# A change to a kernel

A Trainium2 kernel in Tile. Each change is traced through the code before it is run; then its result is given, and at the end why.

## The inputs

From the reference program:

~~~python
D_MODEL = 1024
BATCH = 1
SEQ = 256
DEPTH = 2
N_MIXERS = 2
N_HEADS = 16
HEAD_DIM = D_MODEL // N_HEADS
MOBA_BLOCK = 256
MOBA_TOPK = 3
Q_CHUNK = 32
ROPE_THETA = 10000.0
CONV_WIDTH = 3
D_FF = 2816
RMS_EPS = 1e-6
NEG_INF = -1e30
N_CONV_LAYERS = (DEPTH + 1) // 2
N_ATTN_LAYERS = DEPTH // 2
kernel_name = "hybrid_shortconv_moba_convffn"
_drawn_inputs = setup_inputs
def setup_inputs(seed: int = 0) -> dict:
    key = jax.random.key(seed)
    ks = jax.random.split(key, 16)
    D = D_MODEL
    f32 = jnp.float32
    def nrm(k, shape, scale):
        return jax.random.normal(k, shape, dtype=f32) * scale
    return {
        "x": nrm(ks[0], (BATCH, SEQ, D), 1.0),
        "mix_norm": 1.0 + nrm(ks[1], (DEPTH, D), 0.02),
        "sc_w_in": nrm(ks[2], (N_CONV_LAYERS, D, 3 * D), D ** -0.5),
        "sc_w_conv": nrm(ks[3], (N_CONV_LAYERS, CONV_WIDTH, D), CONV_WIDTH ** -0.5),
        "sc_w_out": nrm(ks[4], (N_CONV_LAYERS, D, D), D ** -0.5),
        "moba_w_qkv": nrm(ks[5], (N_ATTN_LAYERS, D, 3 * D), D ** -0.5),
        "moba_w_o": nrm(ks[6], (N_ATTN_LAYERS, D, D), D ** -0.5),
        "ffn_norm": 1.0 + nrm(ks[7], (DEPTH, D), 0.02),
        "ffn_w_up": nrm(ks[8], (DEPTH, D, 2 * D_FF), D ** -0.5),
        "ffn_w_conv": nrm(ks[9], (DEPTH, CONV_WIDTH, 2 * D_FF), CONV_WIDTH ** -0.5),
        "ffn_w_down": nrm(ks[10], (DEPTH, D_FF, D), D_FF ** -0.5),
        "final_norm": 1.0 + nrm(ks[11], (D,), 0.02),
    }
def setup_inputs(seed=0):
    import zlib
    import numpy as np
    out = dict(_drawn_inputs(seed))
    spreads = {}
    factors = {'ffn_norm': 3.469, 'final_norm': 2.827}
    for name, (base, spread) in spreads.items():
        noise = np.random.default_rng([zlib.crc32(name.encode()), seed]).standard_normal(out[name].shape)
        drawn = base * np.exp(spread * noise) if base else spread * noise
        out[name] = __import__('jax').numpy.asarray(drawn.astype(out[name].dtype))
    for name, factor in factors.items():
        out[name] = (out[name] * factor).astype(out[name].dtype)
    return out
~~~

## The kernel

This version passes the check below.

~~~python
from contextlib import ExitStack
import numpy as np
import concourse.bass as bass
import concourse.tile as tile
from concourse import mybir
from concourse._compat import with_exitstack
F32 = mybir.dt.float32
F32R = mybir.dt.float32r
AF = mybir.ActivationFunctionType
ALU = mybir.AluOpType
P = 128
D = 1024
T = 256
DFF = 2816
NH = 16
HD = 64
ND = D // P
NF = DFF // P
EPS = 1e-6
NEG = -1e30
U = 1024
U0 = 3 * 2 * P
LAG_MIX = 3
LAG_FFN = 4
NG = 5
LOADS = 4
SPLITS = 6
NBIG = 14
NT = 10
NPS = 7
WARM = 13
def weight_plan():
    plan = [("first", q) for q in range(4)]
    for j in range(ND):
        if j:
            plan += [("in", 0, 1, j), ("in", 0, 2, j), ("in", 0, 0, j)]
        if j >= LAG_MIX:
            plan.append(("out", 0, j - LAG_MIX))
    plan += [("out", 0, j) for j in range(ND - LAG_MIX, ND)]
    for layer in range(2):
        if layer == 1:
            plan += [("v", h, c) for h in range(2) for c in range(4)]
            for p in range(ND):
                plan += [("q", p), ("k", p)]
            plan += [("o", p) for p in range(ND)]
        for j in range(NF):
            plan += [("up", layer, 0, j), ("up", layer, 1, j)]
            if j >= LAG_FFN:
                plan.append(("down", layer, j - LAG_FFN))
        plan += [("down", layer, j) for j in range(NF - LAG_FFN, NF)]
    return plan
PLAN = weight_plan()
INDEX = {k: i for i, k in enumerate(PLAN)}
NU = len(PLAN)
WIDTH = [U0 if k[0] == "first" else U for k in PLAN]
CHUNKS = [[0], [1], [2], [3], [4]]
while CHUNKS[-1][-1] + 1 < NU:
    _s = CHUNKS[-1][-1] + 1
    CHUNKS.append(list(range(_s, min(_s + 2, NU))))
CHUNK_OF = {u: (c, sum(WIDTH[v] for v in us if v < u)) for c, us in enumerate(CHUNKS) for u in us}
CHUNK_WIDTH = [sum(WIDTH[u] for u in us) for us in CHUNKS]
CHUNK_START = [P * sum(CHUNK_WIDTH[:c]) for c in range(len(CHUNKS))]
class InOrder:
    def __init__(self, tc, engine):
        self.tc, self.engine, self.last = tc, engine, None
    def __getattr__(self, name):
        f = getattr(self.engine, name)
        def call(*args, **kw):
            r = f(*args, **kw)
            if self.last is not None:
                self.tc.add_manual_dep(
                    r.ins,
                    self.last.name,
                    mybir.DependencyInfo(
                        mybir.DependencyClass.NoSync, mybir.DependencyReason.DATA
                    ),
                    reason="issue order",
                )
            self.last = r.ins
            return r
        return call
@with_exitstack
def trunk(ctx: ExitStack, tc: tile.TileContext, x, wall, gains, small, ropes, masks, out):
    nc = tc.nc
    V, S, G, E = (InOrder(tc, e) for e in (nc.vector, nc.scalar, nc.gpsimd, nc.tensor))
    cp = ctx.enter_context(tc.tile_pool(name="cp", bufs=1))
    wp = ctx.enter_context(tc.tile_pool(name="wp", bufs=LOADS))
    ap_ = ctx.enter_context(tc.tile_pool(name="act", bufs=2))
    pp = ctx.enter_context(tc.tile_pool(name="pp", bufs=4, space=bass.MemoryType.PSUM))
    xt = [cp.tile([P, 2, T], F32, name=f"xt{i}") for i in range(4)]
    gn_c = cp.tile([P, NG * ND], F32, name="gn_c")
    sm = cp.tile([P, 3 * ND + 2 * 3 * 2 * NF], F32, name="sm")
    rope_c = cp.tile([P, 4, T], F32, name="rope_c")
    mk = cp.tile([P, P + T + 2], F32, name="mk")
    ones = cp.tile([P, P], F32, name="ones")
    def gain(i, m):
        return gn_c[:, i * ND + m : i * ND + m + 1]
    def mix_tap(t, j):
        o = t * ND + j
        return sm[:, o : o + 1]
    def ffn_tap(layer, t, half, j):
        o = 3 * ND + ((layer * 3 + t) * 2 + half) * NF + j
        return sm[:, o : o + 1]
    state = {"dma": 0, "split": 0}
    raw, hi, lo = {}, {}, {}
    def load_chunk():
        c = state["dma"]
        state["dma"] += 1
        w = CHUNK_WIDTH[c]
        raw[c] = wp.tile([P, w], F32, name=f"raw{c}", tag="raw", bufs=LOADS)
        s = CHUNK_START[c]
        nc.sync.dma_start(raw[c], wall[s : s + P * w].rearrange("(p f) -> p f", p=P))
    def split_next():
        u = state["split"]
        if u >= NU:
            return
        state["split"] += 1
        c, o = CHUNK_OF[u]
        while state["dma"] <= min(c + LOADS - 1, len(CHUNKS) - 1):
            load_chunk()
        w = WIDTH[u]
        src = raw[c][:, o : o + w]
        hi[u] = wp.tile([P, w], F32R, name=f"hi{u}", tag="hi", bufs=SPLITS)
        lo[u] = wp.tile([P, w], F32R, name=f"lo{u}", tag="lo", bufs=SPLITS)
        S.activation(hi[u], src, AF.Copy)
        V.tensor_sub(lo[u], src, hi[u].bitcast(F32))
    def unit(key):
        u = INDEX[key]
        while state["split"] <= u:
            split_next()
        return hi[u], lo[u]
    tasks = []
    def spawn(*gens):
        tasks.extend(gens)
    def slot(splits=1):
        for _ in range(splits):
            split_next()
        for g in sorted(tasks, key=lambda g: g.__name__ != "rotate"):
            if next(g, StopIteration) is StopIteration:
                tasks.remove(g)
    def bank(name, tag="b"):
        return pp.tile([P, 2, T], F32, name=name, tag=tag, bufs=4)
    class Norm:
        def __init__(self):
            self.xh, self.xl, self.acc = [None] * ND, [None] * ND, None
    def xslice(m):
        return xt[m // 2][:, m % 2, :]
    def square(i, pair, nm, engine=None):
        sq = ap_.tile([P, 2, T], F32, name=f"sq{i}_{pair}", tag="big", bufs=NBIG)
        if engine is None:
            S.activation(sq, xt[pair], AF.Square)
        else:
            engine.tensor_mul(sq, xt[pair], xt[pair])
        if pair == 0:
            nm.acc = sq
        else:
            acc = ap_.tile([P, 2, T], F32, name=f"acc{i}_{pair}", tag="big", bufs=NBIG)
            G.tensor_add(acc, nm.acc, sq)
            nm.acc = acc
    def scaled(i, pair, nm):
        for m in (2 * pair, 2 * pair + 1):
            xh = ap_.tile([P, T], F32R, name=f"xh{i}_{m}", tag=f"xh{m}", bufs=1)
            xl = ap_.tile([P, T], F32R, name=f"xl{i}_{m}", tag=f"xl{m}", bufs=1)
            S.activation(xh, xslice(m), AF.Copy, scale=gain(i, m))
            V.scalar_tensor_tensor(
                xl, xslice(m), gain(i, m), xh.bitcast(F32), op0=ALU.mult, op1=ALU.subtract
            )
            nm.xh[m], nm.xl[m] = xh, xl
    def prep(i, pair, nm):
        scaled(i, pair, nm)
        if pair:
            square(i, pair - 1, nm)
        if pair == 3:
            square(i, pair, nm)
            split_next()
            split_next()
    def table(func):
        t = ap_.tile([P, 1], F32, name="table", tag="table", bufs=1)
        S.activation(t, ones[:, 0:1], func)
    def finish_norm(i, nm, squared=False, cols=False, tag="b"):
        ps = bank(f"ss{i}", tag=tag)
        total = half_tile(f"total{i}")
        G.tensor_add(total, nm.acc[:, 0, :], nm.acc[:, 1, :])
        E.matmul(ps[:, 0, :], ones, total, start=True, stop=True)
        if cols:
            for t in range(2):
                E.matmul(
                    ps[:, 1, t : t + 1],
                    total[:, t * P : (t + 1) * P],
                    ones[:, 0:1],
                    start=False,
                    stop=True,
                    skip_group_check=True,
                )
        n = T + 2 if cols else T
        rms = ap_.tile([P, T + 2], F32, name=f"rms{i}", tag="rms", bufs=1)
        ss = ps.rearrange("p a t -> p (a t)")[:, :n]
        mean = ap_.tile([P, T + 2], F32, name=f"mean{i}", tag="mean", bufs=1)
        V.tensor_scalar(mean[:, :n], ss, 1.0 / D, EPS, op0=ALU.mult, op1=ALU.add)
        S.activation(rms[:, :n], mean[:, :n], AF.Sqrt)
        nm.r = ap_.tile([P, T + 2], F32, name=f"rstd{i}", tag="rstd", bufs=2)
        V.reciprocal(nm.r[:, :n], rms[:, :n])
        if squared:
            nm.r2 = ap_.tile([P, T], F32, name=f"rstd2{i}", tag="rstd2", bufs=1)
            V.tensor_mul(nm.r2, nm.r[:, :T], nm.r[:, :T])
    def passes(dst, w, a, start, stop):
        wh, wl = w
        ah, al = a
        kw = {"skip_group_check": True}
        E.matmul(dst, wh, ah, start=start, stop=False, **kw)
        E.matmul(dst, wh, al, start=False, stop=False, **kw)
        E.matmul(dst, wl, ah, start=False, stop=stop, **kw)
    def project(dst, w, nm, ks=range(ND), start=True):
        wh, wl = w
        for k in ks:
            s = slice(k * P, (k + 1) * P)
            passes(
                dst, (wh[:, s], wl[:, s]), (nm.xh[k], nm.xl[k]), start=start and k == 0, stop=k == ND - 1
            )
    class Accum:
        def __init__(self, name):
            self.b = [bank(f"{name}{i}", tag="a") for i in range(4)]
        def add(self, key, a, first, last, ms=range(ND)):
            wh, wl = unit(key)
            for m in ms:
                s = slice(m * P, (m + 1) * P)
                passes(
                    self.b[m // 2][:, m % 2, :],
                    (wh[:, s], wl[:, s]),
                    a,
                    start=first and m % 2 == 0,
                    stop=last,
                )
        def finish(self, keys, parts, then):
            for pair in range(4):
                for m in (2 * pair, 2 * pair + 1):
                    for n, (key, a) in enumerate(zip(keys, parts)):
                        self.add(key, a, False, n == len(keys) - 1, [m])
                V.tensor_add(xt[pair], xt[pair], self.b[pair])
                if pair:
                    then(pair - 1)
            then(3)
    def split_act(h, l, v):
        S.activation(h, v, AF.Copy)
        V.tensor_sub(l, v, h.bitcast(F32))
    def half_tile(name):
        return ap_.tile([P, T], F32, name=name, tag="t", bufs=NT)
    def pair_tile(name):
        return ap_.tile([P, 2, T], F32, name=name, tag="big", bufs=NBIG)
    def split_tiles(name):
        return tuple(
            ap_.tile([P, T], F32R, name=name + c, tag="ps" + c, bufs=NPS) for c in "hl"
        )
    def taps(y, src, w):
        S.activation(y, src, AF.Copy, scale=w(2))
        V.scalar_tensor_tensor(y[:, 1:], src[:, : T - 1], w(1), y[:, 1:], op0=ALU.mult, op1=ALU.add)
        V.scalar_tensor_tensor(y[:, 2:], src[:, : T - 2], w(0), y[:, 2:], op0=ALU.mult, op1=ALU.add)
    V.memset(ones, 1.0)
    nc.sync.dma_start(gn_c, gains)
    for i in range(4):
        nc.sync.dma_start(xt[i], x[:, 2 * i : 2 * i + 2, :])
        load_chunk()
    nc.sync.dma_start(sm, small)
    ident = mk[:, 0:P]
    causal1 = mk[:, P : P + T]
    causal0 = causal1[:, P:T]
    hmask = [mk[:, P + T + h : P + T + h + 1] for h in range(2)]
    table(AF.Sqrt)
    busy = bank("busy", tag="a")
    for _ in range(WARM):
        E.matmul(busy[:, 0, :P], ones, ones, start=True, stop=True)
    nm = Norm()
    ys = {}
    def mix_cv(j, cv_ps, out_y):
        cn, cv, y = (half_tile(f"{n}{j}") for n in ("cn", "cv", "y"))
        V.tensor_mul(cn, cv_ps[:, 0, :], nm0.r2)
        V.tensor_mul(cv, cv_ps[:, 1, :], cn)
        yield
        taps(y, cv, lambda t: mix_tap(t, j))
        G.tensor_mul(y, y, nm0.r[:, :T])
        out_y.append(y)
    def mix_b(j, b_ps, in_y):
        yield
        yb = half_tile(f"yb{j}")
        V.tensor_mul(yb, b_ps[:, 0, :], in_y[0])
        yield
        ys[j] = split_tiles(f"ys{j}")
        split_act(*ys[j], yb)
    nm0 = nm
    cv_ps, b_ps = bank("cv0"), bank("b0")
    dsts = (cv_ps[:, 0, :], cv_ps[:, 1, :], b_ps[:, 0, :])
    for q in range(4):
        scaled(0, q, nm)
        square(0, q, nm, G)
        wh, wl = unit(("first", q))
        for k2 in range(2):
            for i, dst in enumerate(dsts):
                s = slice((2 * i + k2) * P, (2 * i + k2 + 1) * P)
                k = 2 * q + k2
                passes(
                    dst, (wh[:, s], wl[:, s]), (nm.xh[k], nm.xl[k]), start=k == 0 and i != 1, stop=k == 7
                )
    for q in range(3):
        split_next()
    nc.sync.dma_start(rope_c, ropes)
    nc.sync.dma_start(mk, masks)
    box0, cv0_ps, b0_ps = [], cv_ps, b_ps
    for j in range(1, ND):
        cv_ps, b_ps, box = bank(f"cv{j}"), bank(f"b{j}"), []
        project(cv_ps[:, 0, :], unit(("in", 0, 1, j)), nm)
        if j == 1:
            finish_norm(0, nm, squared=True, tag="a")
            spawn(mix_cv(0, cv0_ps, box0), mix_b(0, b0_ps, box0))
            slot(0)
            split_next()
        else:
            slot(1 + (j == 2))
        project(cv_ps[:, 1, :], unit(("in", 0, 2, j)), nm, start=False)
        spawn(mix_cv(j, cv_ps, box))
        slot()
        project(b_ps[:, 0, :], unit(("in", 0, 0, j)), nm)
        spawn(mix_b(j, b_ps, box))
        slot()
        if j >= LAG_MIX:
            if j == LAG_MIX:
                acc = Accum("mo")
            acc.add(("out", 0, j - LAG_MIX), ys[j - LAG_MIX], j == LAG_MIX, False)
            slot()
    for j in range(ND - LAG_MIX, ND - 2):
        acc.add(("out", 0, j), ys[j], False, False)
        slot()
    while tasks:
        slot(0)
    nm = Norm()
    acc.finish(
        [("out", 0, j) for j in (ND - 2, ND - 1)],
        [ys[j] for j in (ND - 2, ND - 1)],
        lambda pair: prep(1, pair, nm),
    )
    def ffn(layer, nm, i, then):
        acc, ps = Accum(f"fo{layer}"), {}
        gus = {}
        def whole(j):
            gn, y = pair_tile(f"gn{layer}_{j}"), pair_tile(f"gy{layer}_{j}")
            s, p = half_tile(f"s{layer}_{j}"), half_tile(f"p{layer}_{j}")
            V.tensor_mul(gn, gus[j], nm.r[:, None, :T].to_broadcast([P, 2, T]))
            yield
            for h in range(2):
                taps(y[:, h, :], gn[:, h, :], lambda t: ffn_tap(layer, t, h, j))
            yield
            S.activation(s, y[:, 0, :], AF.Silu)
            V.tensor_mul(p, s, y[:, 1, :])
            yield
            ps[j] = split_tiles(f"ps{layer}_{j}")
            split_act(*ps[j], p)
        for j in range(NF):
            gu = gus[j] = bank(f"gu{layer}_{j}")
            wg, wu = unit(("up", layer, 0, j)), unit(("up", layer, 1, j))
            if j == 0:
                for ks in ((0, 1), (2, 3), (4, 5), (6, 7)):
                    project(gu[:, 0, :], wg, nm, ks)
                    project(gu[:, 1, :], wu, nm, ks, start=False)
                slot()
                slot()
            else:
                project(gu[:, 0, :], wg, nm)
                if j == 1:
                    finish_norm(i, nm)
                    table(AF.Silu)
                    spawn(whole(0))
                slot()
                project(gu[:, 1, :], wu, nm, start=False)
                spawn(whole(j))
                slot()
            if j >= LAG_FFN:
                acc.add(("down", layer, j - LAG_FFN), ps[j - LAG_FFN], j == LAG_FFN, False)
                slot()
        for j in range(NF - LAG_FFN, NF - 2):
            acc.add(("down", layer, j), ps[j], False, False)
            slot()
        while tasks:
            slot(0)
        table(AF.Sqrt)
        acc.finish(
            [("down", layer, j) for j in (NF - 2, NF - 1)],
            [ps[j] for j in (NF - 2, NF - 1)],
            then,
        )
    nm2 = Norm()
    ffn(0, nm, 1, lambda pair: prep(2, pair, nm2))
    nm = nm2
    vz = [cp.tile([P, NH, P], F32, name=f"vz{t}") for t in range(2)]
    rope = cp.tile([P, 4, T], F32, name="rope")
    for t in range(2):
        G.memset(vz[t], 0.0)
    def evac_v(half, vps):
        for t in range(2):
            src = vps[t].rearrange("p a t -> p (a t)").rearrange("p (h d) -> p h d", d=HD)
            for e in range(2):
                S.activation(
                    vz[t][:, half * 8 + e : half * 8 + 8 : 2, e * HD : (e + 1) * HD],
                    src[:, e::2, :],
                    AF.Copy,
                    scale=nm.r[:, T + t : T + t + 1],
                )
            yield
    def scale_rope():
        for i in range(4):
            G.tensor_mul(rope[:, i, :], rope_c[:, i, :], nm.r[:, :T])
            yield
    for half in range(2):
        vps = [bank(f"v{half}_{t}") for t in range(2)]
        for c in range(4):
            wh, wl = unit(("v", half, c))
            for k2 in range(2):
                k = 2 * c + k2
                s = slice(k2 * 512, (k2 + 1) * 512)
                for t in range(2):
                    ts_ = slice(t * P, (t + 1) * P)
                    dst = vps[t].rearrange("p a t -> p (a t)")
                    kw = {"skip_group_check": True}
                    E.matmul(dst, nm.xh[k][:, ts_], wh[:, s], start=k == 0, stop=False, **kw)
                    E.matmul(dst, nm.xl[k][:, ts_], wh[:, s], start=False, stop=False, **kw)
                    E.matmul(dst, nm.xh[k][:, ts_], wl[:, s], start=False, stop=k == 7, **kw)
            if half == 0 and c == 3:
                finish_norm(2, nm, cols=True)
                spawn(scale_rope())
            if c == 3:
                spawn(evac_v(half, vps))
            slot()
            if c == 3 and half == 0:
                table(AF.Exp)
    os_, qs, prs, pts = {}, {}, {}, {}
    def rotate(p, ps):
        rot, t1, qk, kz = (pair_tile(f"{n}{p}") for n in ("rot", "t1", "qk", "kz"))
        S.activation(rot[0:64], ps[64:128], AF.Copy)
        S.activation(rot[64:128], ps[0:64], AF.Copy)
        V.tensor_mul(t1, ps, rope[:, 0:2, :])
        G.tensor_mul(rot, rot, rope[:, 2:4, :])
        yield
        V.tensor_add(qk, t1, rot)
        for h in range(2):
            S.activation(kz[:, h, :], qk[:, 1, :], AF.Copy, scale=hmask[h])
        qs[p] = (qk[:, 0, :], kz)
    def scores(p):
        q, kz = qs.pop(p)
        s0 = bank(f"s0_{p}", tag="a" if p < ND - 3 else "b")
        s1 = bank(f"s1_{p}", tag="a" if p < ND - 3 else "b")
        E.matmul(s0[:, :, :P], q[:, 0:P], kz[:, :, :P], start=True, stop=True)
        E.matmul(s1, q[:, P:T], kz, start=True, stop=True)
        spawn(softmax(p, s0, s1))
    def softmax(p, s0, s1):
        sm0, sm1 = pair_tile(f"sm0_{p}"), pair_tile(f"sm1_{p}")
        mx, nmx, sums, inv = (
            ap_.tile([P, 4], F32, name=f"{n}{p}", tag=n) for n in ("mx", "nmx", "sums", "inv")
        )
        parts = [
            (2 * h + t, src[:, h, :n], dst[:, h, :n], msk)
            for h in range(2)
            for t, (src, dst, msk, n) in enumerate(((s0, sm0, causal0, P), (s1, sm1, causal1, T)))
        ]
        for c, src, dst, msk in parts:
            V.tensor_tensor_reduce(
                dst, src, msk, op0=ALU.add, op1=ALU.max, scale=1.0, scalar=-3.0e38,
                accum_out=mx[:, c : c + 1],
            )
        V.tensor_scalar(nmx, mx, -1.0, None, op0=ALU.mult)
        yield
        for c, _, dst, _ in parts:
            S.activation(dst, dst, AF.Exp, bias=nmx[:, c : c + 1], accum_out=sums[:, c : c + 1])
        yield
        V.reciprocal(inv, sums)
        for c, _, dst, _ in parts:
            V.tensor_scalar(dst, dst, inv[:, c : c + 1], None, op0=ALU.mult)
        prs[p] = (sm0, sm1)
    def transpose(p):
        sm0, sm1 = prs.pop(p)
        pts[p] = []
        for h in range(2):
            pt = bank(f"pt{p}_{h}", tag="a" if p < ND - 3 else "b").rearrange("p a t -> p (a t)")
            E.transpose(pt[:, 0:P], sm0[:, h, 0:P], ident)
            E.transpose(pt[:, P:T], sm1[:, h, 0:P], ident)
            E.transpose(pt[:, T : T + P], sm1[:, h, P:T], ident)
            sb = pair_tile(f"ptsb{p}_{h}").rearrange("p a t -> p (a t)")[:, : T + P]
            if h == 0:
                S.activation(sb, pt[:, : T + P], AF.Copy)
            else:
                V.tensor_copy(sb, pt[:, : T + P])
            pts[p].append(sb)
    def values(p):
        pt = pts.pop(p)
        o = bank(f"o{p}")
        kw = {"skip_group_check": True}
        for h in range(2):
            v0, v1 = vz[0][:, 2 * p + h, :], vz[1][:, 2 * p + h, :]
            E.matmul(o[:, 0, :], v0, pt[h][:, 0:T], start=h == 0, stop=False, **kw)
            E.matmul(o[:, 0, P:T], v1, pt[h][:, T : T + P], start=False, stop=h == 1, **kw)
        os_[p] = tuple(
            ap_.tile([P, T], F32R, name=f"o{c}{p}", tag=f"o{c}{p}", bufs=1) for c in "hl"
        )
        split_act(*os_[p], o[:, 0, :])
    def attention():
        if qs:
            scores(min(qs))
        if pts:
            values(min(pts))
        if prs:
            transpose(min(prs))
    for p in range(ND):
        qk_ps = bank(f"qk{p}")
        project(qk_ps[:, 0, :], unit(("q", p)), nm)
        slot()
        project(qk_ps[:, 1, :], unit(("k", p)), nm, start=False)
        spawn(rotate(p, qk_ps))
        slot()
        attention()
    acc = Accum("ao")
    def end(p):
        if p == 0:
            values(ND - 4)
        if p == 1:
            scores(ND - 1)
            transpose(ND - 3)
            next(tasks[-1])
        if p == 2:
            values(ND - 3)
            transpose(ND - 2)
        if p == 3:
            values(ND - 2)
            transpose(ND - 1)
        if p == 4:
            values(ND - 1)
            table(AF.Sqrt)
    for p in range(ND - 2):
        acc.add(("o", p), os_[p], p == 0, False)
        slot()
        end(p)
    nm = Norm()
    acc.finish(
        [("o", p) for p in (ND - 2, ND - 1)],
        [os_[p] for p in (ND - 2, ND - 1)],
        lambda pair: prep(3, pair, nm),
    )
    xg, squares = {}, {}
    ss_ps = None
    def add_squares(sq, first, final):
        for t in range(2):
            for h in range(2):
                E.matmul(
                    ss_ps[:, 0, t : t + 1],
                    sq[:, h, t * P : (t + 1) * P],
                    ones[:, 0:1],
                    start=first and t == 0 and h == 0,
                    stop=final and h == 1,
                    skip_group_check=True,
                )
    def then(pair):
        nonlocal ss_ps
        sq, xg[pair] = pair_tile(f"sq4_{pair}"), pair_tile(f"xg{pair}")
        squares[pair] = sq
        S.activation(sq, xt[pair], AF.Square)
        if pair in (1, 2):
            acc = squares[pair] = pair_tile(f"acc4_{pair}")
            G.tensor_add(acc, squares[pair - 1], sq)
        if pair == 3:
            ss_ps = bank("ss4")
            add_squares(squares[2], True, False)
            add_squares(squares[3], False, True)
        for h in range(2):
            S.activation(xg[pair][:, h, :], xt[pair][:, h, :], AF.Copy, scale=gain(4, 2 * pair + h))
    ffn(1, nm, 3, then)
    mean, rms, r = (ap_.tile([P, 2], F32, name=f"{n}4", tag=f"{n}4", bufs=1) for n in ("mean", "rms", "r"))
    V.tensor_scalar(mean, ss_ps[:, 0, 0:2], 1.0 / D, EPS, op0=ALU.mult, op1=ALU.add)
    S.activation(rms, mean, AF.Sqrt)
    V.reciprocal(r, rms)
    r_ps = bank("r4")
    for t in range(2):
        dg = half_tile(f"dg{t}")[:, :P]
        V.tensor_scalar(dg, ident, r[:, t : t + 1], None, op0=ALU.mult)
        E.matmul(r_ps[:, 0, t * P : (t + 1) * P], ones, dg, start=t == 0, stop=t == 1, skip_group_check=True)
    for pair in range(4):
        o = pair_tile(f"of{pair}")
        cuts = (0, 1, 2) if pair == 0 else (0, 2)
        for a, b in zip(cuts, cuts[1:]):
            V.tensor_mul(
                o[:, a:b, :], xg[pair][:, a:b, :], r_ps[:, 0:1, :].to_broadcast([P, b - a, T])
            )
            (nc.sync if pair % 2 else nc.scalar).dma_start(
                out[:, 2 * pair + a : 2 * pair + b, :], o[:, a:b, :]
            )
def shape_constants():
    half = HD // 2
    inv = np.float32(10000.0) ** (-np.arange(half, dtype=np.float32) / np.float32(half))
    ang = np.arange(T, dtype=np.float32)[:, None] * inv.astype(np.float32)[None, :]
    cos, sin = np.cos(ang).T, np.sin(ang).T
    c4 = np.concatenate([cos] * 4, 0)
    s4 = np.concatenate([-sin, -sin, sin, sin], 0)
    scale = np.float32(HD**-0.5)
    ropes = np.stack([c4 * scale, c4, s4 * scale, s4], 1).astype(np.float32)
    masks = np.zeros((P, P + T + 2), np.float32)
    masks[:, :P] = np.eye(P)
    row, col = np.arange(P)[:, None], np.arange(P)[None, :]
    masks[:, 2 * P : 3 * P] = np.where(col <= row, 0.0, NEG)
    for h in range(2):
        masks[:, P + T + h] = (np.arange(P) // 32) % 2 == h
    return ropes, masks
def kernel(**inputs):
    import concourse.bacc as bacc
    from concourse.bass_utils import run_bass_kernel_spmd
    a = {k: np.asarray(v) for k, v in inputs.items()}
    def columns(w, c):
        return w[:, c].reshape(ND, P, len(c)).transpose(1, 0, 2)
    def head_columns(base, p):
        h = base + 2 * p * HD + np.arange(2 * HD).reshape(2, 2, HD // 2)
        return h.transpose(1, 0, 2).reshape(-1)
    def weight(key):
        kind = key[0]
        if kind == "first":
            w = a["sc_w_in"][0].reshape(4, 2, P, 3, ND, P)[key[1], :, :, :, 0, :]
            return w[:, :, [1, 2, 0]].transpose(1, 2, 0, 3)
        if kind == "in":
            return columns(a["sc_w_in"][0], key[2] * D + key[3] * P + np.arange(P))
        if kind == "out":
            return a["sc_w_out"][0][key[2] * P : (key[2] + 1) * P]
        if kind == "up":
            return columns(a["ffn_w_up"][key[1]], key[2] * DFF + key[3] * P + np.arange(P))
        if kind == "down":
            return a["ffn_w_down"][key[1]][key[2] * P : (key[2] + 1) * P]
        if kind == "v":
            w = a["moba_w_qkv"][0][:, 2 * D + key[1] * 512 : 2 * D + (key[1] + 1) * 512]
            return w.reshape(ND, P, 512)[2 * key[2] : 2 * key[2] + 2].transpose(1, 0, 2)
        if kind in "qk":
            return columns(a["moba_w_qkv"][0], head_columns(D * "qk".index(kind), key[1]))
        return a["moba_w_o"][0][key[1] * P : (key[1] + 1) * P]
    units = [np.ascontiguousarray(weight(k)).reshape(P, -1) for k in PLAN]
    wall = np.concatenate(
        [np.concatenate([units[u] for u in us], 1).reshape(-1) for us in CHUNKS]
    )
    gains = np.stack(
        [a["mix_norm"][0], a["ffn_norm"][0], a["mix_norm"][1], a["ffn_norm"][1], a["final_norm"]]
    )
    small = np.concatenate(
        [a["sc_w_conv"][0].reshape(3 * ND, P), a["ffn_w_conv"].reshape(2 * 3 * 2 * NF, P)]
    ).T
    ropes, masks = shape_constants()
    arrays = {
        "x": a["x"][0].T.reshape(ND, P, T).transpose(1, 0, 2),
        "wall": wall,
        "gains": gains.reshape(NG * ND, P).T,
        "small": small,
        "ropes": ropes,
        "masks": masks,
    }
    arrays = {k: np.ascontiguousarray(v) for k, v in arrays.items()}
    nc = bacc.Bacc("TRN2", target_bir_lowering=False, num_devices=1)
    args = [
        nc.dram_tensor(n, v.shape, mybir.dt.from_np(v.dtype), kind="ExternalInput").ap()
        for n, v in arrays.items()
    ]
    args.append(nc.dram_tensor("out", (P, ND, T), F32, kind="ExternalOutput").ap())
    with tile.TileContext(nc) as tc:
        trunk(tc, *args)
    r = run_bass_kernel_spmd(nc, [arrays], core_ids=[0])
    got = np.asarray(r.results[0]["out"])
    return np.ascontiguousarray(got.transpose(2, 1, 0).reshape(1, T, D))
~~~

## The check

Each version is built for the chip and then run in the instruction-level simulator with its race detector on. The run must end, and the outputs must be finite and agree with the reference within bounds. A version can fail by a data race, a semaphore race, a deadlock, NaN or inf, wrong values, a read of memory that it has not written, or a refusal by the build. The simulator fills memory that was never written with NaN and refuses most reads of bytes that still belong to an earlier tile. Tile gives a tile its slot at its first write; tiles of one tag take their slots in the order in which the code first writes them, while other ready work may be reordered; a deadlock over slots is found when the kernel is built. The race detector takes semaphore waits and drains, with what follows from them, as order. Queue order serves between TensorE's matmuls and transposes, except in the row-tile case below; on another engine it does not order a compute instruction's write after an earlier compute instruction's read, whatever the distance. It also counts as data races, when nothing orders them, two engines on one PSUM bank and 32-partition quadrant, reads included; two matmuls from different row tiles of one tiling mode into one bank and quadrant; and two Pool instructions in which different Q7 cores both read or both write the same 16 partitions, the cores being counted from each operand's start partition. A wait on an engine's compute instruction covers its earlier compute instructions. Most reads of SBUF or PSUM bytes last written under another tensor's name are refused, padding included.

## Change 1, to the kernel above

~~~diff
--- before.py
+++ after.py
@@ -195,9 +195,7 @@
         n = T + 2 if cols else T
         rms = ap_.tile([P, T + 2], F32, name=f"rms{i}", tag="rms", bufs=1)
         ss = ps.rearrange("p a t -> p (a t)")[:, :n]
-        mean = ap_.tile([P, T + 2], F32, name=f"mean{i}", tag="mean", bufs=1)
-        V.tensor_scalar(mean[:, :n], ss, 1.0 / D, EPS, op0=ALU.mult, op1=ALU.add)
-        S.activation(rms[:, :n], mean[:, :n], AF.Sqrt)
+        S.activation(rms[:, :n], ss, AF.Sqrt, bias=eps, scale=1.0 / D)
         nm.r = ap_.tile([P, T + 2], F32, name=f"rstd{i}", tag="rstd", bufs=2)
         V.reciprocal(nm.r[:, :n], rms[:, :n])
         if squared:
@@ -256,6 +254,8 @@
         V.scalar_tensor_tensor(y[:, 1:], src[:, : T - 1], w(1), y[:, 1:], op0=ALU.mult, op1=ALU.add)
         V.scalar_tensor_tensor(y[:, 2:], src[:, : T - 2], w(0), y[:, 2:], op0=ALU.mult, op1=ALU.add)
     V.memset(ones, 1.0)
+    eps = cp.tile([P, 1], F32, name="eps")
+    V.memset(eps, EPS)
     nc.sync.dma_start(gn_c, gains)
     for i in range(4):
         nc.sync.dma_start(xt[i], x[:, 2 * i : 2 * i + 2, :])
@@ -559,19 +559,20 @@
         sq, xg[pair] = pair_tile(f"sq4_{pair}"), pair_tile(f"xg{pair}")
         squares[pair] = sq
         S.activation(sq, xt[pair], AF.Square)
-        if pair in (1, 2):
-            acc = squares[pair] = pair_tile(f"acc4_{pair}")
-            G.tensor_add(acc, squares[pair - 1], sq)
+        if pair in (1, 3):
+            total = pair_tile(f"total4_{pair}")
+            engine, one, two = (G, 0, 1) if pair == 1 else (V, 1, 2)
+            engine.tensor_add(total, squares[one], squares[two])
+            squares[pair // 2 + 1] = total
         if pair == 3:
             ss_ps = bank("ss4")
             add_squares(squares[2], True, False)
-            add_squares(squares[3], False, True)
+            add_squares(sq, False, True)
         for h in range(2):
             S.activation(xg[pair][:, h, :], xt[pair][:, h, :], AF.Copy, scale=gain(4, 2 * pair + h))
     ffn(1, nm, 3, then)
-    mean, rms, r = (ap_.tile([P, 2], F32, name=f"{n}4", tag=f"{n}4", bufs=1) for n in ("mean", "rms", "r"))
-    V.tensor_scalar(mean, ss_ps[:, 0, 0:2], 1.0 / D, EPS, op0=ALU.mult, op1=ALU.add)
-    S.activation(rms, mean, AF.Sqrt)
+    rms, r = (ap_.tile([P, 2], F32, name=f"{n}4", tag=f"{n}4", bufs=1) for n in ("rms", "r"))
+    S.activation(rms, ss_ps[:, 0, 0:2], AF.Sqrt, bias=eps, scale=1.0 / D)
     V.reciprocal(r, rms)
     r_ps = bank("r4")
     for t in range(2):
~~~

### Trace

1. The diff, hunk by hunk.
- Hunk 1, `finish_norm`: removes the `mean` tile (tag `mean`) and its VectorE `tensor_scalar`. The ScalarE `Sqrt` now reads `ss` (PSUM bank `ss{i}`, tag "a" or "b") with `bias=eps, scale=1.0 / D` and writes `rms[:, :n]`, n = 256 or 258.
- Hunk 2: adds the SBUF tile `eps`, [128, 1] fp32 in pool `cp`, written by `V.memset(eps, EPS)`.
- Hunk 3, `then(pair)`: replaces `acc4_1`, `acc4_2` by `total4_1` (GpSimd) and `total4_3` (VectorE), tag `big`. It changes the indices into `squares`, and the second `add_squares` takes `sq`.
- Hunk 4: removes `mean4`. The final `Sqrt` reads `ss_ps[:, 0, 0:2]` (bank `ss4`, tag "b") with the same bias and scale.

2. Hunk 2: who writes `eps` before its first read? `V.memset(eps, EPS)` stands right after `V.memset(ones, 1.0)` and fills all 128 partitions of the one column. The first read is in `finish_norm(0, nm, squared=True, tag="a")` at j == 1 of the mixer loop. `finish_norm` is defined above the assignment, but the name is a closure variable of `trunk` and is bound by the time of the call. The read is a tracked read-after-write across VectorE and ScalarE, for which Tile emits the semaphore. The tile has its own tag in a pool of one buffer and is never rewritten. Its VectorE neighbours are the `ones` memset and the first `xl` instruction of `scaled(0, 0, nm)`, which touch other tiles. Space grows by one padded column, while the tags `mean` (1032 bytes a partition) and `mean4` go away.

3. Hunks 1 and 4: is the value the same, and are the operands legal? The Trainium skill, "ScalarE: Activation LUTs", gives ACTIVATE as func(scale · in + bias), with the bias allowed as a [128,1] per-partition operand. The new line computes sqrt(ss / 1024 + 1e-6), the same as the removed pair `op0=ALU.mult, op1=ALU.add` followed by `Sqrt`. The skill, "PSUM — Partial Sum Buffer", lists ScalarE as a reader of PSUM. The input is fp32 PSUM, the bias fp32 SBUF, the scale an immediate, and the output fp32 SBUF, so each operand fits its engine.

4. Hunk 1: does the moved read cover only written PSUM columns? `E.matmul(ps[:, 0, :], ones, total, start=True, stop=True)` writes flat columns 0..255. For `finish_norm(2, nm, cols=True)`, n = 258, and `ps[:, 1, t : t + 1]` for t = 0, 1 writes flat columns 256 and 257. The read `ss = ps.rearrange(...)[:, :n]` spans 0..257 there and 0..255 for i = 0, 1, 3, which matches the writes column for column. In hunk 4, `ss_ps[:, 0, t : t + 1]` for t = 0, 1 writes columns 0 and 1, and the read takes `0:2`.

5. Waits that go with the removed blocks. Removed are VectorE waiting on TensorE for `ps`, ScalarE waiting on VectorE for `mean`, and the write-after-read on the single `mean` slot. In their place ScalarE reads the bank directly, a read-after-write on the same tile, and Tile orders it behind the matmuls. Can two engines meet on the bank? After the matmuls the `Sqrt` is the only accessor of `ss{i}` and of `ss4`, and the slot's next owner waits for the release, which depends on that read.

6. Does the later release of the bank close a cycle over slots? The bank is now freed by a ScalarE instruction. In `ffn` at j == 1, tag "b" holds `gu{layer}_0`, `gu{layer}_1` and `ss{i}`, three of four. The `Sqrt` needs the matmul, which needs `total` from GpSimd, and earlier ScalarE work (splits, squares), all written earlier in the code. The `Sqrt` stood at this place in the ScalarE order before and already depended on the matmul through `mean`; it loses one dependency and gains only `eps`. Later matmuls that want the slot come after it in the code, so the waits all point backwards.

7. Hunk 3 by hand. `Accum.finish` calls `then(0)`, `then(1)`, `then(2)`, `then(3)` in that order. Call sq0..sq3 the four tiles `sq4_{pair}`.
- pair 0: `squares[0] = sq0`.
- pair 1: `squares[1] = sq1`; engine G, one = 0, two = 1; total4_1 = sq0 + sq1; `squares[1 // 2 + 1]` = `squares[1]` = total4_1.
- pair 2: `squares[2] = sq2`; 2 is not in (1, 3), nothing is added.
- pair 3: `squares[3] = sq3`; engine V, one = 1, two = 2; total4_3 = total4_1 + sq2 = sq0 + sq1 + sq2; `squares[3 // 2 + 1]` = `squares[2]` = total4_3.

Is a square dropped or counted twice? `add_squares(squares[2], True, False)` takes total4_3, since the reassignment precedes it, and `add_squares(sq, False, True)` takes sq3. The sum is sq0 + sq1 + sq2 + sq3, each once, added in the same order as `acc4_1`, `acc4_2` did.

8. The accumulation flags on `ss4`. The eight matmuls run (t, h) = (0,0), (0,1), (1,0), (1,1) twice. Only the first has `start=True`; it clears the written-bits of the bank and writes column 0. (0,1) adds, (1,0) finds column 1 clear and overwrites, (1,1) adds, and the second call adds four times. Both columns end as full sums over 1024 features.

9. The new `V.tensor_add(total, squares[1], squares[2])`. Its inputs are total4_1 (written by GpSimd) and sq2 (written by ScalarE), both whole [128, 2, 256] tiles starting at partition 0, fully written, and tracked by Tile. Before it on VectorE is `V.tensor_add(xt[3], xt[3], self.b[3])`; after it comes `V.reciprocal(r, rms)`, which depends on it through the matmuls and the `Sqrt`. None shares a tile with it. On GpSimd one add remains, of two ScalarE outputs.

10. Slots of tag `big`, NBIG = 14. First writes in order: sq0, xg0, sq1, total4_1, xg1, sq2, xg2, sq3, total4_3, xg3, ten tiles, as many as before. Then come of0..of3, fourteen in all. Even with no release among them they fit the 14 slots, once the `gn`/`gy` tiles of `ffn` are freed by readers that the `slot()` calls issued earlier. sq2 and total4_1 live one call longer, which the count absorbs.

11. Weighing. No fault was found. The re-indexed sum is complete by step 7, and the fused `Sqrt` computes the same expression. The riskiest new access is the ScalarE read of 258 PSUM columns in `finish_norm(2, nm, cols=True)`, closed by the matmuls into `ps[:, 0, :]` and `ps[:, 1, t : t + 1]` on the same tile. The version is expected to build, run to the end and agree with the reference.

Verdict before the run: it passes the check (chance of passing: 92 in 100).

### Result

The version passed the check.

## Why change 1 passed

A near version read memory that it had not written, or went out of bounds:

~~~text
RuntimeError: Attempt to read data for sbuf tensor acc4_1_7365 (id: 1054) accessed memory that's potentially conflicting with
  - gy1_16_6704 (line 247, id: 977)
~~~

From that version to this one:

~~~diff
--- before.py
+++ after.py
@@ -561,10 +561,12 @@
         S.activation(sq, xt[pair], AF.Square)
         if pair in (1, 3):
-            acc = squares[pair - pair // 2] = pair_tile(f"acc4_{pair}")
-            (G if pair == 1 else V).tensor_add(acc, squares[pair // 2], squares[pair - pair // 2])
+            total = pair_tile(f"total4_{pair}")
+            engine, one, two = (G, 0, 1) if pair == 1 else (V, 1, 2)
+            engine.tensor_add(total, squares[one], squares[two])
+            squares[pair // 2 + 1] = total
         if pair == 3:
             ss_ps = bank("ss4")
             add_squares(squares[2], True, False)
-            add_squares(squares[3], False, True)
+            add_squares(sq, False, True)
         for h in range(2):
             S.activation(xg[pair][:, h, :], xt[pair][:, h, :], AF.Copy, scale=gain(4, 2 * pair + h))
~~~

The fragile place was the re-indexed sum in `then(pair)`, where `squares[1]` first holds `sq4_1` and must then hold the partial sum. The passing version reads before it rebinds: `engine.tensor_add(total, squares[one], squares[two])` comes before `squares[pair // 2 + 1] = total`. Pair 1 gives sq0 + sq1, pair 3 adds sq2, and `add_squares(sq, False, True)` adds sq3.

The near version rebound first: `acc = squares[pair - pair // 2] = pair_tile(f"acc4_{pair}")`. At pair 1 that index is 1 - 0 = 1, so `tensor_add(acc, squares[pair // 2], squares[pair - pair // 2])` took `squares[0]` and `acc4_1` itself as inputs, and `sq4_1` was dropped. That add is the first instruction to touch `acc4_1`, so the input held nothing under that name. The message names both tiles: `acc4_1` and `gy1_16`, an earlier `big` tile of `ffn` that last owned those bytes. The cause is in the code; the rule is the check's: most reads of bytes last written under another tile's name are refused, and so was this add's. Pair 3 repeats the fault with `squares[2]` and `acc4_3` (not run).

The original `acc = squares[pair] = pair_tile(...)` also rebound first, but read `squares[pair - 1]` and the local `sq`, never the rebound entry. On a chip the near version would add stale convolution values into the final norm (not run).

The trace in hindsight. Step 7 decided it. Step 7 ran pairs 0 to 3, resolved each index to a tile written earlier, and found every square counted once; this is the place where the near version broke. The recount of step 10 holds: ten `big` tiles in `then`, four `of` tiles, fourteen against `NBIG = 14`. The result settles, for the build and the simulator, that `Sqrt` with a PSUM input, `bias=eps` and an immediate scale is accepted (step 3) and that the banks' release by ScalarE closes no slot cycle (step 6). Step 11 named the PSUM read as riskiest; the near version points at `then(pair)`.

To carry over. When a change rebinds an entry of a dict of tiles such as `squares` next to an instruction that reads from it, resolve each index to a tile for every trip in Python's order, and check that no input has become the newly allocated, unwritten output tile.
